# A change to a kernel

A Trainium2 kernel in raw Bass. Each change is traced through the code before it is run; then its result is given, and at the end why.

## The inputs

From the reference program:

~~~python
D_MODEL = 1024
BATCH = 1
SEQ = 256
DEPTH = 1
CHUNK = 64
N_MEM = 256
SB_HEADS = 8
SB_HEAD_DIM = 64
SB_WIDTH = SB_HEADS * SB_HEAD_DIM
SB_BLOCK = 128
CONV_CH = 256
CONV_WIDTH = 31
SSM_CH = 256
SSM_GROUP = 16
SSM_GROUPS = SSM_CH // SSM_GROUP
SSM_STATE = 64
MIX_WIDTH = SB_WIDTH + CONV_CH + SSM_CH
IN_PROJ = 3 * SB_WIDTH + 2 * CONV_CH + SSM_CH
XA_HEADS = 4
XA_HEAD_DIM = D_MODEL // XA_HEADS
XA_WIDTH = XA_HEADS * XA_HEAD_DIM
FFN_HIDDEN = ((int(math.ceil(8 * D_MODEL / 3)) + 255) // 256) * 256
EPS = 1e-6
CTX_LEN = 256
GRID_W = 64
ML_WIDTH = D_MODEL // 2
ML_HEADS = 4
ML_HEAD_DIM = ML_WIDTH // ML_HEADS
ML_CHUNK = 128
GLA_WIDTH = D_MODEL - ML_WIDTH
GLA_HEADS = 4
GLA_DV = GLA_WIDTH // GLA_HEADS
GLA_KEY_WIDTH = GLA_WIDTH // 2
GLA_DK = GLA_KEY_WIDTH // GLA_HEADS
GLA_RANK = 16
GLA_TAU = 16.0
GLA_CHUNK = 64
CONV_W = 3
MIX_WIDTH_2 = ML_WIDTH + GLA_WIDTH
P_TOTAL = sum(PROJ_WIDTHS)
PEER_HEADS = 8
PEER_NKEYS = 128
PEER_TOPK = 16
PEER_QDIM = 256
def setup_inputs(seed=0):
    out = dict(first_inputs(seed))
    for name, value in second_inputs(seed + 1).items():
        if name != "x":
            out[name + "_2"] = value
    return out
def setup_inputs(seed=0):
    import zlib
    import numpy as np
    out = dict(_drawn_inputs(seed))
    spreads = {}
    factors = {'norm_mix_g': 3.025,
     'sb_q_norm_g': 8.0,
     'sb_k_norm_g': 8.0,
     'conv_dw_b': 2.975,
     'conv_ln_g': 5.95,
     'conv_ln_b': 6.282,
     'ssm_lam_re': 8.0,
     'ssm_b_re': 2.695,
     'ssm_c_re': 2.701,
     'branch_norm_g': 3.648,
     'norm_xa_g': 8.0,
     'norm_mem_g': 8.0,
     'xa_q_norm_g': 8.0,
     'xa_k_norm_g': 8.0,
     'norm_ffn_g': 4.634,
     'ctx_2': 2.835,
     'b_mod_2': 4.27,
     'norm1_g_2': 8.0,
     'ml_norm_g_2': 200.0,
     'gla_lr_w2_2': 2.88,
     'gla_alpha_b_2': 21.824,
     'gla_norm_g_2': 41.558,
     'norm2_g_2': 64.0,
     'norm_f_g_2': 24.328,
     'c_ctx_2': 2.979,
     'ml_conv_w_2': 8.0}
    for name, (base, spread) in spreads.items():
        noise = np.random.default_rng([zlib.crc32(name.encode()), seed]).standard_normal(out[name].shape)
        drawn = base * np.exp(spread * noise) if base else spread * noise
        out[name] = jnp.asarray(drawn.astype(out[name].dtype))
    for name, factor in factors.items():
        out[name] = (out[name] * factor).astype(out[name].dtype)
    return out
~~~

## The kernel

This version passes the check below. Parts that the changes do not touch are left out, as marked.

~~~python
from contextlib import ExitStack
import concourse.bass as bass
from concourse import mybir
ALU = mybir.AluOpType
ACT = mybir.ActivationFunctionType
AX = mybir.AxisListType
F32 = mybir.dt.float32
U32 = mybir.dt.uint32
I32 = mybir.dt.int32
P = 128
D = 1024
KD = D // P
T = 256
TB = T // P
EPS = 1e-6
RING, SLOT = 6, 2048
BANKS = 4
SB_H, SB_D = 8, 64
SB_SCALE = SB_D ** -0.5
CW = 31
CLIP = 30.0
NEVER = -1e30
NS = 8
MAGIC = 12582912.0
PI_A, PI_B, PI_C = 6.28125, 0.0019350051879882812, 3.0199160505563e-07
TURN = 6.2831845
XH, XD = 4, 256
FH = 2816
FB = FH // P
MH = 4
GC = 64
NE = 128
PH, TOPK = 8, 16
COLS = {}
# ... lines 35 to 43 left out
NPAR = _at
class Products:
    def __init__(self):
        self.number, self.bank, self.takers, self.rank = {}, {}, {}, {}
        self.count, self.turn = 0, 0
        self.takes = {}
        self.in_bank = [None] * BANKS
    def add(self, key, takers, banked=True):
        assert key not in self.number, key
        self.number[key] = self.count
        self.count += 1
        self.takers[key] = takers
        before = None
# ... lines 57 to 65 left out
class Area:
    def __init__(self, ap, size):
        self.ap, self.size, self.at, self.top = ap, size, 0, 0
    def take(self, *shape, parts=P, dt=None):
        n = 1
        for s in shape:
            n *= s
        a = self.ap[0:parts, self.at:self.at + n]
        self.at += n
        assert self.at <= self.size, (self.at, self.size)
        if dt is not None:
            a = a.bitcast(dt)
        names = "abcde"[:len(shape)]
        if len(shape) > 1:
            a = a.rearrange(f"p ({' '.join(names)}) -> p {' '.join(names)}", **{n: s for n, s in zip(names, shape)})
        return a
def program(nc, d):
    plan = Products()
    items, released = [], []
    with ExitStack() as ctx:
        def sb(name, shape, dt=F32):
            t = ctx.enter_context(nc.sbuf_tensor(name, shape, dt))
            return t[tuple(slice(0, n) for n in shape)]
        def sem(name):
            return ctx.enter_context(nc.semaphore(name))
        ring = sb("ring", [P, RING, SLOT])
        x = sb("x", [P, KD, T])
        hh = sb("hh", [P, 2, KD, T])
        other, h = hh[:, 0], hh[:, 1]
        par = sb("par", [P, NPAR])
        ident = sb("ident", [P, P])
        ones = sb("ones", [P, P])
        iota = sb("iota", [P, P])
        idx = sb("idx", [P, 3, T])
        eps = sb("eps", [P, 1])
        mod = sb("mod", [P, 6, KD, 2])
        gain = sb("gain", [P, 3, KD])
        big = sb("big", [P, NE * T])
        ps = ctx.enter_context(nc.psum_tensor("ps", [P, 8, 512], F32))
        sums = ps[:, 4:8, :].rearrange("p b (h t) -> p (b h) t", t=T)
        def col(name, i=0, parts=P):
            at, n = COLS[name]
            assert i < n
            return par[0:parts, at + i:at + i + 1]
        def cols(name):
            at, n = COLS[name]
            return par[:, at:at + n]
# ... lines 113 to 198 left out
        pq = area.take(2 * PH, T)
# ... lines 200 to 208 left out
        side = area.take(2, TB, PH, TOPK, dt=U32)
        side_f = area.take(2, TB, PH, TOPK)
        hit = area.take(PH, TOPK, TOPK)
        keys3 = area.take(3, TB, PH, TOPK)
        bsum = area.take(TB, PH)
        g_all = big.rearrange("p (t e) -> p t e", e=NE)
        spare = other.rearrange("p k t -> p (k t)")
        hot = spare.rearrange("p (n s e) -> p n s e", n=8, s=2)
        std_f = spare[:, 4 * T:5 * T]
        act_e = spare[:, 0:2 * T].rearrange("p (n t) -> p n t", n=2)
        w_e = spare[:, 2 * T:4 * T].rearrange("p (n t) -> p n t", n=2)
        loaded = sem("inputs_loaded")
        in_ring = [sem(f"weights_in_slot{i}") for i in range(RING)]
        made = sem("product_made")
        drained = {"dve": sem("products_taken_by_vector"), "act": sem("products_taken_by_scalar")}
        chain = {n: sem(f"{n}_step_done") for n in ("dve", "act", "pool")}
        flags = {}
        def flag(name):
            if name not in flags:
                flags[name] = sem(name)
            return flags[name]
        def number(key):
            return plan.number[key] + 1
        class Steps:
            def __init__(self, eng, name):
                self.eng, self.name, self.n = eng, name, 0
                self.taken = 0
            def link(self, ins):
                self.n += 1
                ins.then_inc(chain[self.name], 1)
                self.eng.wait_ge(chain[self.name], self.n)
            def product(self, key):
                self.eng.wait_ge(made, number(key))
                return ps[:, plan.bank[key], :]
            def took(self, key, ins):
                self.taken += 1
                assert plan.rank[key, self.name] == self.taken, key
                ins.then_inc(drained[self.name], 1)
            def after(self, key, taker=None):
                for r in ([taker] if taker else plan.takers[key]):
                    self.eng.wait_ge(drained[r], plan.rank[key, r])
            def wait(self, name, n=1):
                self.eng.wait_ge(flag(name), n)
        block = ctx.enter_context(nc.Block())
        @block.tensor
        def _(pe):
            open_items = []
            def after(key, taker=None):
                for r in ([taker] if taker else plan.takers[key]):
                    pe.wait_ge(drained[r], plan.rank[key, r])
            def begin(key, *takers):
                before = plan.add(key, takers)
                if before is not None:
                    after(before)
                return ps[:, plan.bank[key], :]
            def weights(name, i, width=SLOT):
                n = len(items)
                items.append((name, i, width))
                released.append(None)
                open_items.append(n)
                pe.wait_ge(in_ring[n % RING], 16 * (n // RING + 1))
                return ring[:, n % RING, 0:width]
            def release():
                for n in open_items:
                    released[n] = plan.count
                open_items.clear()
            def mm(out, lhsT, rhs, start=True, stop=True):
                return nc.tensor.matmul(out, lhsT, rhs, start=start, stop=stop, skip_group_check=True)
            def project(key, takers, name, i, rhs, nk=KD, halves=2, n=T):
                bank = begin(key, *takers)
                w = weights(name, i, halves * nk * P).rearrange("p (m k c) -> p m k c", m=halves, k=nk)
                for m in range(halves):
                    for k in range(nk):
                        last = mm(bank[:, m * n:(m + 1) * n], w[:, m, k, :], rhs(k), k == 0, k == nk - 1)
                last.then_inc(made, 1)
                release()
            def total(key, parts, takers=("act",), n=T, ones_=None):
                bank = begin(key, *takers)
                for i, part in enumerate(parts):
                    last = mm(bank[:, 0:n], ones if ones_ is None else ones_, part, i == 0, i == len(parts) - 1)
                last.then_inc(made, 1)
            def tokens(key, takers, w, act, block_):
                bank = begin(key, *takers)
                for k in range(KD):
                    last = mm(bank, act[:, k, block_ * P:(block_ + 1) * P], w[k // 4][:, k % 4, :], k == 0, k == KD - 1)
                last.then_inc(made, 1)
# ... lines 295 to 304 left out
            last.then_inc(made, 1)
            pe.wait_ge(flag("h_ready"), 1)
            project("u", ("dve",), "w_in", 8, hk)
            after("b_t")
# ... lines 309 to 365 left out
            def scores(hd):
                rows = slice(64 * (hd % 2), 64 * (hd % 2) + 64)
                bank = begin(("z", hd), "dve")
                mm(bank[:, 0:T], qk[rows, 4 + hd // 2, 0:P], qk[rows, hd // 2, :])
                mm(bank[:, T:T + P], qk[rows, 4 + hd // 2, P:T], qk[rows, hd // 2, P:T]).then_inc(made, 1)
            def later(hd):
                pe.wait_ge(flag("softplus_ready"), 2 * (hd + 1))
                s = z_p[:, hd % 2, :]
                bank = begin(("later", hd), "dve")
                mm(bank[:, 0:T], lower, s[:, 0:T], True, False)
                mm(bank[:, P:T], ones, s[:, T:T + P], False, True)
                mm(bank[:, T:T + P], lower, s[:, T:T + P]).then_inc(made, 1)
            def weighted(pair):
                bank = begin(("o", pair), "act")
                for hd in (2 * pair, 2 * pair + 1):
                    pe.wait_ge(flag("sb_weights_ready"), hd + 1)
                    out = bank[64 * (hd % 2):64 * (hd % 2) + 64, :]
                    w = z_w[:, hd % 4, :]
                    vh = slice(SB_D * hd, SB_D * hd + SB_D)
                    mm(out[:, 0:T], v_sb[:, 0, vh], w[:, 0:T], True, False)
                    last = mm(out[:, P:T], v_sb[:, 1, vh], w[:, T:T + P], False, True)
                last.then_inc(made, 1)
# ... lines 388 to 428 left out
            def xa_scores(hd):
                pe.wait_ge(flag("xa_heads_ready"), hd + 1)
                bank = begin(("xs", hd), "dve", "act")
                for b in range(TB):
                    for j in range(2):
                        last = mm(bank[:, b * T:(b + 1) * T], xq[:, 2 * hd + j, b * P:(b + 1) * P], xk[:, 2 * hd + j, :],
                                  j == 0, j == 1)
                last.then_inc(made, 1)
# ... lines 437 to 476 left out
            pe.wait_ge(flag("other_ready"), 2)
            pe.wait_ge(flag("h_ready"), 4)
            def both(key, taker, w, m=P):
                bank = begin(key, taker)
                for k in range(KD):
                    last = mm(bank[0:m, :].rearrange("p (a t) -> p a t", a=2), w[:, k, :], hh[:, :, k, :], k == 0, k == KD - 1)
                last.then_inc(made, 1)
# ... lines 484 to 602 left out
            total("peer_sum", [sq[:, k, :] for k in range(KD)])
            pe.wait_ge(flag("h_ready"), 5)
            for i in range(PH):
                project(("pq", i), ("act",), "peer_wq", i, hk)
# ... lines 607 to 624 left out
            hot_ready, w_made, w_read = flag("one_hot_ready"), flag("expert_weights_made"), flag("expert_weights_read")
            def expert_weights(n, half, static):
                pe.wait_ge(hot_ready, n + 1)
                if not static:
                    pe.wait_ge(w_read, n - 1)
                for q in range(4):
                    last = mm(ps[:, half, q * NE:(q + 1) * NE], hot[:, 4 * half + q, 0, :], hot[:, 4 * half + q, 1, :])
                last.then_inc(w_made, 1)
            for half in range(2):
                expert_weights(half, half, True)
            with pe.Fori(1, T // 8) as i:
                for half in range(2):
                    expert_weights(2 * i + half, half, False)
            s_made, s_read = flag("activations_made"), flag("activations_read")
            e_ready, e_added = flag("weighted_ready"), flag("experts_added")
            pe.wait_ge(w_read, T // 4)
            def activations(c, q, n_use, static):
                slot = 2 * (q // 2)
                if q % 2 == 0:
                    pe.wait_ge(in_ring[slot], n_use(slot))
                if not (static and q < 2):
                    pe.wait_ge(s_read, c - 1)
                w = ring[:, slot, :].rearrange("p (m k e) -> p m k e", m=2, k=KD)
                for k in range(KD):
                    last = mm(ps[:, q % 2, 0:T], w[:, q % 2, k, :], h[:, k, :], k == 0, k == KD - 1)
                last.then_inc(s_made, 1)
            def add_experts(c, q, n_use, first_=False):
                slot = 2 * (q // 2) + 1
                if q % 2 == 0:
                    pe.wait_ge(in_ring[slot], n_use(slot))
                pe.wait_ge(e_ready, c + 1)
                w = ring[:, slot, (q % 2) * D:(q % 2 + 1) * D]
                for m in range(KD):
                    last = mm(sums[:, m, :], w[:, m * P:(m + 1) * P], w_e[:, q % 2, :], first_ and m % 2 == 0, False)
                last.then_inc(e_added, 1)
            before = {s_: 16 * len([n for n in range(len(items)) if n % RING == s_]) for s_ in range(4)}
            for q in range(4):
                activations(q, q, lambda s_: before[s_] + 16, True)
                if q:
                    add_experts(q - 1, q - 1, lambda s_: before[s_] + 16, q == 1)
            with pe.Fori(1, NE // 4) as i:
                use = lambda s_: 16 * i + (before[s_] + 16)
                for q in range(4):
                    activations(4 * i + q, q, use, False)
                    add_experts(4 * i + (q - 1), (q - 1) % 4, use)
            add_experts(NE - 1, 3, None)
            pe.wait_ge(flag("squares_ready"), 12)
            total("final_sum", [h[:, k, :] for k in range(KD)])
        @block.sync
        def _(sp):
            sp.dma_start(par[:, :], d["par"]).then_inc(loaded, 16)
            sp.dma_start(ssb, d["ssm_bc"]).then_inc(flag("ssm_bc_loaded"), 16)
            sp.dma_start(x[:, :, :], d["x"]).then_inc(flag("x_loaded"), 16)
            sp.dma_start(other, d["mem"]).then_inc(flag("mem_loaded"), 16)
            for n, (name, i, width) in enumerate(items):
                if (name, i) == ("xa_wo", 0):
                    sp.wait_ge(made, number(("xv", 1, 1)))
                    sp.dma_start(other, d["ctx"]).then_inc(flag("ctx_loaded"), 16)
                if n >= RING:
                    sp.wait_ge(made, released[n - RING])
                sp.dma_start(ring[:, n % RING, 0:width], d[name][i]).then_inc(in_ring[n % RING], 16)
            last_in = {s_: max(n for n in range(len(items)) if n % RING == s_) for s_ in range(4)}
            s_made, e_added = flag("activations_made"), flag("experts_added")
            def load_experts(pair, p):
                sp.dma_start(ring[:, 2 * p, :], d["peer_u"][pair]).then_inc(in_ring[2 * p], 16)
            def load_outputs(pair, p):
                sp.dma_start(ring[:, 2 * p + 1, :], d["peer_v"][pair]).then_inc(in_ring[2 * p + 1], 16)
            for p in range(2):
                sp.wait_ge(made, released[last_in[2 * p]])
                load_experts(p, p)
                sp.wait_ge(made, released[last_in[2 * p + 1]])
                load_outputs(p, p)
            with sp.Fori(1, NE // 4) as i:
                for p in range(2):
                    sp.wait_ge(s_made, 4 * i + (2 * p - 2))
                    load_experts(2 * i + p, p)
                    sp.wait_ge(e_added, 4 * i + (2 * p - 2))
                    load_outputs(2 * i + p, p)
            sp.wait_ge(flag("output_ready"), 1)
            sp.dma_start(d["out"], x).then_inc(flag("stored"), 16)
            sp.wait_ge(flag("stored"), 16)
        @block.vector
        def _(dve):
            v = nc.vector
# ... lines 709 to 712 left out
            def rounded_off(out, f, tmp):
                link(v.tensor_scalar(tmp, f, MAGIC, None, ALU.add))
                link(v.tensor_scalar(tmp, tmp, MAGIC, None, ALU.subtract))
                link(v.tensor_tensor(out, f, tmp, ALU.subtract))
            def reciprocal_std(key, n=T, at=0):
                s.after(key, "act")
                r = std[:, at, 0:n]
                link(v.reciprocal(r, r))
                return r
# ... lines 722 to 774 left out
            for k in range(KD):
                last = v.scalar_tensor_tensor(h[:, k, :], x[:, k, :], col("mix_g", k), r, ALU.mult, ALU.mult)
            last.then_inc(flag("h_ready"), 1)
            bank = s.product("u")
            s.took("u", v.tensor_copy(u.rearrange("p a t -> p (a t)"), bank))
# ... lines 780 to 811 left out
            for j in range(CW):
                for a in range(2):
# ... lines 814 to 818 left out
                    ins.then_inc(flag("taps_done"), 1)
                    dve.wait_ge(flag("taps_done"), max(1, 2 * j + a))
            for g in range(6):
                bank = s.product(("mod", g))
# ... lines 823 to 853 left out
            def logits(hd):
                bank = s.product(("z", hd))
                s.took(("z", hd), v.tensor_scalar(z_s[:, hd % 2, :], bank[:, 0:384], SB_SCALE, None, ALU.mult))
                s.after(("z", hd))
                v.tensor_scalar(z_e[:, hd % 2, :], z_s[:, hd % 2, :], CLIP, None, ALU.min).then_inc(flag("z_clipped"), 1)
            def softplus(hd):
                s.wait("z_log_ready", hd + 1)
                v.tensor_tensor(z_p[:, hd % 2, :], z_s[:, hd % 2, :], z_e[:, hd % 2, :], ALU.max)\
                    .then_inc(flag("z_max_ready"), 1)
            def exponents(hd):
                bank = s.product(("later", hd))
                if hd >= 4:
                    dve.wait_ge(made, number(("o", (hd - 4) // 2)))
                s.took(("later", hd), v.tensor_tensor(z_w[:, hd % 4, :], z_s[:, hd % 2, :], bank[:, 0:384],
                                                           ALU.subtract))
                s.after(("later", hd))
# ... lines 870 to 891 left out
            def add_to_x(key, i):
                bank = s.product((key, i))
                two = x[:, 2 * i:2 * i + 2, :].rearrange("p a t -> p (a t)")
                s.took((key, i), v.tensor_tensor(two, two, bank, ALU.add))
            for i in range(4):
                add_to_x("mix_out", i)
            def normed(key, src, dst, gain, at):
                r = reciprocal_std(key, T, at)
                for k in range(KD):
                    last = v.scalar_tensor_tensor(dst[:, k, :], src[:, k, :], col(gain, k), r, ALU.mult, ALU.mult)
                return last
# ... lines 903 to 917 left out
            def top(hd):
                bank = s.product(("xs", hd)).rearrange("p (b t) -> p b t", b=2)
                s.took(("xs", hd), v.tensor_reduce(xs[:, hd, 0:2], bank, AX.X, ALU.max))
                s.after(("xs", hd), "dve")
                v.tensor_scalar(xs[:, hd, 2:4], xs[:, hd, 0:2], -1.0 / 16, None, ALU.mult).then_inc(flag("xa_max_ready"), 1)
            def shares(hd):
                s.after(("xs", hd), "act")
                link(v.reciprocal(xs[:, hd, 6:8], xs[:, hd, 4:6]))
                for b in range(TB):
                    last = v.tensor_scalar(xp[:, hd % 2, b, :], xp[:, hd % 2, b, :], xs[:, hd, 6 + b:7 + b], None, ALU.mult)
                last.then_inc(flag("xa_probs_ready"), 1)
            def outputs(hd):
                bank = s.product(("xo", hd))
                s.took(("xo", hd), v.tensor_copy(xo[:, 2 * hd:2 * hd + 2, :].rearrange("p a t -> p (a t)"), bank))
# ... lines 932 to 939 left out
            def modulated(key, src, dst, which, at, g_, shift, done):
                r = reciprocal_std(key, T, at)
                for k in range(KD):
                    last = v.scalar_tensor_tensor(dst[:, k, :], src[:, k, :], gain[:, g_, k:k + 1], r, ALU.mult, ALU.mult)
                link(last)
                for k in range(KD):
                    last = v.tensor_scalar(dst[:, k, :], dst[:, k, :], mod[:, shift, k, which:which + 1], None, ALU.add)
                last.then_inc(flag(done), 1)
# ... lines 948 to 999 left out
            def running(dst, src, r, part, backwards, op, initial, by):
                lo, hi = part
                a, b = dst[r, lo:hi], src[r, lo:hi]
                if backwards:
                    a, b = a[:, ::-1], b[:, ::-1]
                return v.tensor_tensor_scan(a, one(r) if by is None else b, b, initial, *op)
# ... lines 1006 to 1059 left out
            def decays(hd):
                for dr in range(2):
                    bank = s.product(("row", hd, dr))
                    s.after(("row", hd, dr), "act")
                    r = 32 * dr + hd
                    for b in range(4):
                        last = v.tensor_scalar(dec[:, hd % 2, dr, b, :], bank[:, 0:T], gcol[:, b, r:r + 1], 0.0,
                                               ALU.add, ALU.min)
                    s.took(("row", hd, dr), last)
# ... lines 1069 to 1148 left out
            NONE = -3.0e38
            def top16(values, indices, src, rest):
                link(v.max(values[:, 0:8], src))
                v.max_index(indices[:, 0:8], values[:, 0:8], src)
                link(v.match_replace(rest, values[:, 0:8], src, NONE))
                link(v.max(values[:, 8:16], rest))
                return v.max_index(indices[:, 8:16], values[:, 8:16], rest)
# ... lines 1156 to 1181 left out
                link(v.tensor_reduce(bsum[:, b], w3, AX.X, ALU.add))
                link(v.reciprocal(bsum[:, b], bsum[:, b]))
                v.tensor_tensor(w3, w3, bsum[:, b].unsqueeze(2).broadcast_to([P, PH, TOPK]), ALU.mult)\
                    .then_inc(flag("picked"), 1)
            s.after(("keys3", 0), "act")
            s.after(("keys3", 1), "act")
            hot_ready, w_made = flag("one_hot_ready"), flag("expert_weights_made")
            def one_hot(t, half):
                for q in range(4):
                    at = t + q
                    k1, k2, wt = (idx[:, i, bass.ds(at, 1)] for i in range(3))
                    v.tensor_scalar(hot[:, 4 * half + q, 0, :], iota, k1, wt, ALU.is_equal, ALU.mult)
                    last = v.tensor_scalar(hot[:, 4 * half + q, 1, :], iota, k2, None, ALU.is_equal)
                last.then_inc(hot_ready, 1)
            for half in range(2):
                one_hot(4 * half, half)
            with dve.Fori(1, T // 8) as i:
                for half in range(2):
                    dve.wait_ge(w_made, 2 * i + (half - 1))
                    one_hot(8 * i + 4 * half, half)
            s_read, e_ready, e_added = flag("activations_read"), flag("weighted_ready"), flag("experts_added")
            dve.wait_ge(w_made, T // 4)
            def weighted(c, q, static):
                dve.wait_ge(s_read, c + 1)
                if not (static and q < 2):
                    dve.wait_ge(e_added, c - 1)
                v.tensor_tensor(w_e[:, q % 2, :], act_e[:, q % 2, :], g_all[:, :, bass.ds(c, 1)].rearrange("p t o -> p (t o)"),
                                ALU.mult).then_inc(e_ready, 1)
            dve.wait_ge(flag("expert_weights_read"), T // 4)
            for q in range(4):
                weighted(q, q, True)
            with dve.Fori(1, NE // 4) as i:
                for q in range(4):
                    weighted(4 * i + q, q, False)
            dve.wait_ge(e_added, NE)
            for k in range(KD):
                last = v.scalar_tensor_tensor(x[:, k, :], sums[:, k, :], mod[:, 5, k, 0:1], x[:, k, :], ALU.mult, ALU.add)
            last.then_inc(flag("x_final"), 1)
            s.after("final_sum", "act")
            r = std_f
# ... lines 1222 to 1226 left out
        def _(act):
            a_ = nc.scalar.activation
            s = Steps(act, "act")
            def squares(dst, src):
                return a_(dst, src, ACT.Square)
            def std_of(key, count, n=T, at=0):
                bank = s.product(key)
                s.took(key, a_(std[:, at, 0:n], bank[:, 0:n], ACT.Sqrt, bias=eps[:, :], scale=1.0 / count))
            def copy_out(key, dst, src=None, scale=1.0):
                bank = s.product(key)
                s.took(key, a_(dst, bank if src is None else src(bank), ACT.Copy, scale=scale))
            def halves(bank):
                return bank.rearrange("p (a t) -> p a t", a=2)
# ... lines 1240 to 1267 left out
            s.after(("qk", 3), "act")
            a_(sm[:, 21, 0:1], sm[:, 0, 0:1], ACT.Copy).then_inc(flag("squares_ready"), 1)
            s.wait("h_ready")
            for i in range(4):
                if i >= 2:
# ... lines 1273 to 1286 left out
            def log1p_exp(hd):
                s.wait("z_clipped", hd + 1)
                z = z_e[:, hd % 2, :]
                s.link(a_(z, z, ACT.Exp))
                a_(z, z, ACT.Ln, bias=1.0).then_inc(flag("z_log_ready"), 1)
            def exp_weights(hd):
                s.wait("exponents_masked", 2 * (hd + 1))
                w = z_w[:, hd % 4, :]
                a_(w, w, ACT.Exp).then_inc(flag("sb_weights_ready"), 1)
            def heads_out(pair):
                bank = s.product(("o", pair))
                a_(mixed[:, pair, :], bank[:, 0:T], ACT.Copy)
                s.took(("o", pair), squares(sq[:, pair, :], bank[:, 0:T]))
# ... lines 1300 to 1308 left out
            s.after(("o", SB_H // 2 - 1), "act")
            a_(sm[:, 21, 0:1], sm[:, 0, 0:1], ACT.Copy).then_inc(flag("branch_squares_ready"), 1)
            std_of("ssm_sum", 256, T, 0)
            std_of("conv_sum", 256, T, 1)
            s.wait("mixed_ready", 1)
            std_of("sb_sum", 512, T, 0)
            s.wait("mem_loaded", 16)
            squares(sq, other).then_inc(flag("squares_ready"), 1)
            s.wait("mixed_ready", 3)
            std_of("mem_sum", D, T, 0)
# ... lines 1319 to 1321 left out
            def heads_raw(key, i, dst):
                bank = s.product((key, i))
                a_(dst[:, 2 * i:2 * i + 2, :], halves(bank), ACT.Copy)
                s.took((key, i), squares(sq[:, 2 * i:2 * i + 2, :], halves(bank)))
            for i in range(4):
                heads_raw("xk", i, xk)
            s.after(("xk", 3), "act")
            a_(xs[:, 0, 0:1], eps[:, :], ACT.Copy).then_inc(flag("squares_ready"), 1)
            for n in range(2):
                for b in range(TB):
                    copy_out(("xv", n, b), xv[:, b, 512 * n:512 * n + 512])
            s.wait("h_ready", 2)
            for hd in range(XH):
                if hd >= 2:
# ... lines 1336 to 1339 left out
            s.after(("xq", 3), "act")
            a_(xs[:, 0, 0:1], eps[:, :], ACT.Copy).then_inc(flag("squares_ready"), 1)
            s.wait("xk_scaled", 4)
            for hd in range(XH):
# ... lines 1344 to 1346 left out
            def exps(hd):
                s.wait("xa_max_ready", hd + 1)
                if hd >= 2:
                    act.wait_ge(made, number(("xpt", hd - 2)))
                bank = s.product(("xs", hd))
                for b in range(TB):
                    last = a_(xp[:, hd % 2, b, :], bank[:, b * T:(b + 1) * T], ACT.Exp, bias=xs[:, hd, 2 + b:3 + b],
                              scale=1.0 / 16, accum_out=xs[:, hd, 4 + b:5 + b])
                s.took(("xs", hd), last)
            exps(0)
            for hd in range(XH):
                if hd + 1 < XH:
                    exps(hd + 1)
                if hd >= 2:
                    act.wait_ge(made, number(("xo", hd - 2)))
                copy_out(("xpt", hd), xpt[:, hd % 2, :, :], halves)
            s.after(("xa_out", 3), "dve")
            squares(sq, x[:, :, :]).then_inc(flag("squares_ready"), 1)
            std_of("ffn_sum", D, T, 0)
            s.wait("ctx_loaded", 16)
            squares(sq, other).then_inc(flag("squares_ready"), 1)
            std_of("ctx_sum", D, T, 1)
            for j in range(FB):
# ... lines 1370 to 1372 left out
                s.took(("ffn", j), a_(f_e[:, j % 2, :], bank[:, 0:T], ACT.Silu))
            act.wait_ge(made, number("ctx_sum"))
            s.after(("ffn_out", FB // 2 - 1), "dve")
            act.dma_start(lr_w, d["lr_w"]).then_inc(flag("lr_loaded"), 16)
# ... lines 1377 to 1414 left out
            def exps_of_decays(hd):
                for dr in range(2):
                    bank = s.product(("row", hd, dr))
                    if hd >= 2:
                        s.after(("mn", hd - 2, dr), "dve")
                    s.took(("row", hd, dr), a_(floor[:, hd % 2, dr, :], bank[:, T:], ACT.Copy))
                    s.after(("row", hd, dr), "dve")
                    e = dec[:, hd % 2, dr]
                    a_(e, e, ACT.Exp).then_inc(flag("decays_ready"), 1)
# ... lines 1424 to 1448 left out
                if i >= 2:
                    s.wait("mix2_ready", i - 1)
                std_of(("mix2_sum", i), P, 512, i % 2)
            s.after(("mix2_out", 3), "dve")
            squares(sq, x[:, :, :]).then_inc(flag("squares_ready"), 1)
            std_of("peer_sum", D, T, 0)
            for i in range(PH):
                copy_out(("pq", i), pq[:, 2 * i:2 * i + 2, :], halves)
            for b in range(TB):
                for g in range(4):
                    copy_out(("psc", b, g), psc[:, b, 4 * g:4 * g + 4, :].rearrange("p j e -> p (j e)"))
            for b in range(TB):
                s.wait("best_ready", b + 1)
# ... lines 1462 to 1465 left out
            def keep_weights(t, n, half):
                act.wait_ge(w_made, n + 1)
                a_(g_all[:, bass.ds(t, 4), :], ps[:, half, :].rearrange("p (t e) -> p t e", e=NE), ACT.Copy).then_inc(w_read, 1)
            with act.Fori(0, T // 8) as i:
                for half in range(2):
                    keep_weights(8 * i + 4 * half, 2 * i + half, half)
            s_made, s_read, e_ready = flag("activations_made"), flag("activations_read"), flag("weighted_ready")
            act.wait_ge(w_read, T // 4)
            def activate(c, q, static):
                act.wait_ge(s_made, c + 1)
                if not (static and q < 2):
                    act.wait_ge(e_ready, c - 1)
                a_(act_e[:, q % 2, :], ps[:, q % 2, 0:T], ACT.Gelu).then_inc(s_read, 1)
            for q in range(4):
                activate(q, q, True)
            with act.Fori(1, NE // 4) as i:
                for q in range(4):
                    activate(4 * i + q, q, False)
            s.wait("x_final")
            squares(h, x[:, :, :]).then_inc(flag("squares_ready"), 1)
            bank = s.product("final_sum")
            s.took("final_sum", a_(std_f, bank[:, 0:T], ACT.Sqrt, bias=eps[:, :], scale=1.0 / D))
        @block.gpsimd
        def _(pool):
# ... lines 1490 to 1513 left out
            for i in range(2):
                link(g.tensor_scalar(rot[:, i], trig[:, i], MAGIC, None, ALU.add))
                link(g.tensor_scalar(rot[:, i], rot[:, i], MAGIC, None, ALU.subtract))
                g.tensor_tensor(trig[:, i], trig[:, i], rot[:, i], ALU.subtract).then_inc(flag("turns_ready"), 1)
            def before_query(tile, name, fill=0.0):
                for at in (0, T):
                    t = tile[:, at:at + P]
                    g.affine_select(t, t, pattern=[[1, P]], compare_op=ALU.is_gt, fill=fill, base=0,
                                    channel_multiplier=-1).then_inc(flag(name), 1)
            def mask_softplus(hd):
                s.wait("z_max_ready", hd + 1)
                before_query(z_p[:, hd % 2, :], "softplus_ready")
# ... lines 1526 to 1537 left out
            def seen(t, sign, base, n, name):
                g.affine_select(t, t, pattern=[[sign, n]], compare_op=ALU.is_ge, fill=0.0, base=base,
                                channel_multiplier=-sign).then_inc(flag(name), 1)
            for hd in range(MH):
# ... lines 1542 to 1547 left out
                seen(e[:, 1, 3, :], -1, P, T, "decays_masked")
            pool.wait_ge(made, number(("mn", MH - 1, 1)))
            g.memset(att, 0.0).then_inc(flag("att_zeroed"), 1)
            s.wait("att_zeroed")
# ... lines 1552 to 1562 left out
def blocks(w):
    k, n = w.shape
    return w.reshape(k // P, P, n // 256, 2, P).transpose(2, 1, 3, 0, 4).reshape(n // 256, P, -1)
def rows(w, k):
    kk, n = w.shape
    return w.reshape(kk // (P * k), k, P, n).transpose(0, 2, 1, 3).reshape(-1, P, k * n)
def features(a):
    t, f = a.shape
    return a.T.reshape(f // P, P, t).transpose(1, 0, 2)
def lay_out(i):
# ... lines 1573 to 1576 left out
    two = lambda a: np.concatenate([a, a]).reshape(P, 1)
    def gate_bias(a, kind):
        out = np.zeros((P, 1), np.float32)
        for dr in range(2):
            out[32 * dr:32 * dr + MH, 0] = a.reshape(2, 2, MH)[dr, kind]
        return out
# ... lines 1583 to 1620 left out
        for kind in range(2):
# ... lines 1622 to 1625 left out
    for dr in range(2):
        lr[16 * dr:16 * dr + 16, dr] = i["gla_lr_w2_2"][0][dr]
    o["lr_w"] = lr
    o["w2_out"] = blocks(i["w_out_2"][0])
    o["peer_wq"] = blocks(i["peer_wq_2"][0])
    o["peer_keys"] = i["peer_keys_2"][0].reshape(2 * PH, NE, P).transpose(2, 0, 1).reshape(1, P, -1)
    o["peer_u"] = i["peer_u_2"][0].reshape(NE, NE // 2, 2, KD, P).transpose(1, 4, 2, 3, 0).reshape(NE // 2, P, -1)
    o["peer_v"] = i["peer_v_2"][0].reshape(NE, NE // 2, 2 * D).transpose(1, 0, 2)
    return {n: np.ascontiguousarray(a) for n, a in o.items()}
def kernel(**inputs):
    import numpy as _np
    import concourse.bacc as _bacc
    from concourse import mybir as _mybir
    from concourse.bass_utils import run_bass_kernel_spmd as _run
    nc = _bacc.Bacc("TRN2", target_bir_lowering=False, num_devices=1)
    arrays, d = {}, {}
    for name, a in lay_out({n: _np.asarray(a) for n, a in inputs.items()}).items():
        arrays[f"in_{name}"] = a
        d[name] = nc.dram_tensor(f"in_{name}", a.shape, _mybir.dt.from_np(a.dtype), kind="ExternalInput").ap()
    d["out"] = nc.dram_tensor("out_0", (P, KD, T), _mybir.dt.float32, kind="ExternalOutput").ap()
    program(nc, d)
    r = _run(nc, [arrays], core_ids=[0])
    return _np.ascontiguousarray(r.results[0]["out_0"].transpose(1, 0, 2).reshape(D, T).T)[None]
~~~

## The check

Each version is built for the chip and then run in the instruction-level simulator with its race detector on. The run must end, and the outputs must be finite and agree with the reference within bounds. A version can fail by a data race, a semaphore race, a deadlock, NaN or inf, wrong values, a read of memory that it has not written, or a refusal by the build. The simulator fills memory that was never written with NaN and refuses most reads of bytes that still belong to an earlier tile. The race detector takes semaphore waits and drains, with what follows from them, as order. Queue order serves between TensorE's matmuls and transposes, except in the row-tile case below; on another engine it does not order a compute instruction's write after an earlier compute instruction's read, whatever the distance. It also counts as data races, when nothing orders them, two engines on one PSUM bank and 32-partition quadrant, reads included; two matmuls from different row tiles of one tiling mode into one bank and quadrant; and two Pool instructions in which different Q7 cores both read or both write the same 16 partitions, the cores being counted from each operand's start partition. A wait on an engine's compute instruction covers its earlier compute instructions. Most reads of SBUF or PSUM bytes last written under another tensor's name are refused, padding included.

## Change 1, to the kernel above

~~~diff
--- before.py
+++ after.py
@@ -5,6 +5,7 @@
 ACT = mybir.ActivationFunctionType
 AX = mybir.AxisListType
 F32 = mybir.dt.float32
+F32R = mybir.dt.float32r
 U32 = mybir.dt.uint32
 I32 = mybir.dt.int32
 P = 128
@@ -88,19 +89,25 @@
             return t[tuple(slice(0, n) for n in shape)]
         def sem(name):
             return ctx.enter_context(nc.semaphore(name))
-        ring = sb("ring", [P, RING, SLOT])
         x = sb("x", [P, KD, T])
-        hh = sb("hh", [P, 2, KD, T])
-        other, h = hh[:, 0], hh[:, 1]
         par = sb("par", [P, NPAR])
-        ident = sb("ident", [P, P])
         ones = sb("ones", [P, P])
-        iota = sb("iota", [P, P])
-        idx = sb("idx", [P, 3, T])
         eps = sb("eps", [P, 1])
         mod = sb("mod", [P, 6, KD, 2])
         gain = sb("gain", [P, 3, KD])
         big = sb("big", [P, NE * T])
+        shapes = {"ring": [P, RING, SLOT], "hh": [P, 2, KD, T], "tables": [P, 2, P], "idx": [P, 3, T]}
+        def views(prefix, dt):
+            with ExitStack() as place:
+                handles = {n: place.enter_context(nc.sbuf_tensor(prefix + n, shape, dt)) for n, shape in shapes.items()}
+            return {n: t[tuple(slice(0, w) for w in shapes[n])] for n, t in handles.items()}
+        whole, split = views("", F32), views("split_", F32R)
+        ring = whole["ring"]
+        hh = whole["hh"]
+        other, h = hh[:, 0], hh[:, 1]
+        tables = whole["tables"]
+        ident, iota = tables[:, 0], tables[:, 1]
+        idx = whole["idx"]
         ps = ctx.enter_context(nc.psum_tensor("ps", [P, 8, 512], F32))
         sums = ps[:, 4:8, :].rearrange("p b (h t) -> p (b h) t", t=T)
         def col(name, i=0, parts=P):
@@ -212,11 +219,17 @@
         keys3 = area.take(3, TB, PH, TOPK)
         bsum = area.take(TB, PH)
         g_all = big.rearrange("p (t e) -> p t e", e=NE)
-        spare = other.rearrange("p k t -> p (k t)")
-        hot = spare.rearrange("p (n s e) -> p n s e", n=8, s=2)
-        std_f = spare[:, 4 * T:5 * T]
-        act_e = spare[:, 0:2 * T].rearrange("p (n t) -> p n t", n=2)
-        w_e = spare[:, 2 * T:4 * T].rearrange("p (n t) -> p n t", n=2)
+        half_slots = ring.rearrange("p s (n w) -> p (s n) w", n=2)
+        hot = half_slots[:, 8:10, :].rearrange("p a w -> p (a w)").rearrange("p (n s e) -> p n s e", n=8, s=2)
+        u_tile, v_tile = half_slots[:, 0:4, :], half_slots[:, 4:8, :]
+        split_slots = split["ring"].rearrange("p s (n w) -> p (s n) w", n=2)
+        u_high, v_high = split_slots[:, 8:10, :], split_slots[:, 10:12, :]
+        u_low, v_low = split_slots[:, 0:4, :], split_slots[:, 4:8, :]
+        h_high, h_low = split["hh"][:, 0], split["hh"][:, 1]
+        act_e = idx[:, 0:2, :]
+        w_low = split["idx"][:, 0:2, :]
+        w_high = [split["idx"][:, 2, :], split["tables"].rearrange("p a b -> p (a b)")]
+        std_f = idx[:, 0, :]
         loaded = sem("inputs_loaded")
         in_ring = [sem(f"weights_in_slot{i}") for i in range(RING)]
         made = sem("product_made")
@@ -229,6 +242,8 @@
             return flags[name]
         def number(key):
             return plan.number[key] + 1
+        def emptied(slot):
+            return released[max(n for n in range(len(items)) if n % RING == slot)]
         class Steps:
             def __init__(self, eng, name):
                 self.eng, self.name, self.n = eng, name, 0
@@ -637,37 +652,39 @@
                     expert_weights(2 * i + half, half, False)
             s_made, s_read = flag("activations_made"), flag("activations_read")
             e_ready, e_added = flag("weighted_ready"), flag("experts_added")
+            u_split, v_split = flag("u_split"), flag("v_split")
             pe.wait_ge(w_read, T // 4)
-            def activations(c, q, n_use, static):
-                slot = 2 * (q // 2)
-                if q % 2 == 0:
-                    pe.wait_ge(in_ring[slot], n_use(slot))
+            pe.wait_ge(flag("h_split"), 1)
+            def split_mm(out, high, low, rhs_high, rhs_low, first_, last_):
+                mm(out, high, rhs_high, first_, False)
+                mm(out, high, rhs_low, False, False)
+                return mm(out, low, rhs_high, False, last_)
+            def activations(c, q, static):
+                pe.wait_ge(u_split, c + 1)
                 if not (static and q < 2):
                     pe.wait_ge(s_read, c - 1)
-                w = ring[:, slot, :].rearrange("p (m k e) -> p m k e", m=2, k=KD)
                 for k in range(KD):
-                    last = mm(ps[:, q % 2, 0:T], w[:, q % 2, k, :], h[:, k, :], k == 0, k == KD - 1)
+                    e = slice(k * P, (k + 1) * P)
+                    last = split_mm(ps[:, q % 2, 0:T], u_high[:, q % 2, e], u_low[:, q, e], h_high[:, k, :], h_low[:, k, :],
+                                    k == 0, k == KD - 1)
                 last.then_inc(s_made, 1)
-            def add_experts(c, q, n_use, first_=False):
-                slot = 2 * (q // 2) + 1
-                if q % 2 == 0:
-                    pe.wait_ge(in_ring[slot], n_use(slot))
+            def add_experts(c, q, first_=False):
+                pe.wait_ge(v_split, c + 1)
                 pe.wait_ge(e_ready, c + 1)
-                w = ring[:, slot, (q % 2) * D:(q % 2 + 1) * D]
                 for m in range(KD):
-                    last = mm(sums[:, m, :], w[:, m * P:(m + 1) * P], w_e[:, q % 2, :], first_ and m % 2 == 0, False)
+                    e = slice(m * P, (m + 1) * P)
+                    last = split_mm(sums[:, m, :], v_high[:, q % 2, e], v_low[:, q, e], w_high[q % 2], w_low[:, q % 2, :],
+                                    first_ and m % 2 == 0, False)
                 last.then_inc(e_added, 1)
-            before = {s_: 16 * len([n for n in range(len(items)) if n % RING == s_]) for s_ in range(4)}
             for q in range(4):
-                activations(q, q, lambda s_: before[s_] + 16, True)
+                activations(q, q, True)
                 if q:
-                    add_experts(q - 1, q - 1, lambda s_: before[s_] + 16, q == 1)
+                    add_experts(q - 1, q - 1, q == 1)
             with pe.Fori(1, NE // 4) as i:
-                use = lambda s_: 16 * i + (before[s_] + 16)
                 for q in range(4):
-                    activations(4 * i + q, q, use, False)
-                    add_experts(4 * i + (q - 1), (q - 1) % 4, use)
-            add_experts(NE - 1, 3, None)
+                    activations(4 * i + q, q, False)
+                    add_experts(4 * i + (q - 1), (q - 1) % 4)
+            add_experts(NE - 1, 3)
             pe.wait_ge(flag("squares_ready"), 12)
             total("final_sum", [h[:, k, :] for k in range(KD)])
         @block.sync
@@ -683,23 +700,19 @@
                 if n >= RING:
                     sp.wait_ge(made, released[n - RING])
                 sp.dma_start(ring[:, n % RING, 0:width], d[name][i]).then_inc(in_ring[n % RING], 16)
-            last_in = {s_: max(n for n in range(len(items)) if n % RING == s_) for s_ in range(4)}
             s_made, e_added = flag("activations_made"), flag("experts_added")
-            def load_experts(pair, p):
-                sp.dma_start(ring[:, 2 * p, :], d["peer_u"][pair]).then_inc(in_ring[2 * p], 16)
-            def load_outputs(pair, p):
-                sp.dma_start(ring[:, 2 * p + 1, :], d["peer_v"][pair]).then_inc(in_ring[2 * p + 1], 16)
-            for p in range(2):
-                sp.wait_ge(made, released[last_in[2 * p]])
-                load_experts(p, p)
-                sp.wait_ge(made, released[last_in[2 * p + 1]])
-                load_outputs(p, p)
+            for q in range(4):
+                sp.wait_ge(made, emptied(q // 2))
+                sp.dma_start(u_tile[:, q, :], d["peer_u"][q]).then_inc(flag(f"u_in{q}"), 16)
+            for q in range(4):
+                sp.wait_ge(made, emptied(2 + q // 2))
+                sp.dma_start(v_tile[:, q, :], d["peer_v"][q]).then_inc(flag(f"v_in{q}"), 16)
             with sp.Fori(1, NE // 4) as i:
-                for p in range(2):
-                    sp.wait_ge(s_made, 4 * i + (2 * p - 2))
-                    load_experts(2 * i + p, p)
-                    sp.wait_ge(e_added, 4 * i + (2 * p - 2))
-                    load_outputs(2 * i + p, p)
+                for q in range(4):
+                    sp.wait_ge(s_made, 4 * i + (q - 3))
+                    sp.dma_start(u_tile[:, q, :], d["peer_u"][4 * i + q]).then_inc(flag(f"u_in{q}"), 16)
+                    sp.wait_ge(e_added, 4 * i + (q - 3))
+                    sp.dma_start(v_tile[:, q, :], d["peer_v"][4 * i + q]).then_inc(flag(f"v_in{q}"), 16)
             sp.wait_ge(flag("output_ready"), 1)
             sp.dma_start(d["out"], x).then_inc(flag("stored"), 16)
             sp.wait_ge(flag("stored"), 16)
@@ -1185,6 +1198,10 @@
                     .then_inc(flag("picked"), 1)
             s.after(("keys3", 0), "act")
             s.after(("keys3", 1), "act")
+            s.wait("h_high_ready")
+            dve.wait_ge(made, number(("pq", PH - 1)))
+            v.tensor_tensor(h_low, h, other, ALU.subtract).then_inc(flag("h_split"), 1)
+            dve.wait_ge(made, emptied(RING - 2))
             hot_ready, w_made = flag("one_hot_ready"), flag("expert_weights_made")
             def one_hot(t, half):
                 for q in range(4):
@@ -1200,19 +1217,36 @@
                     dve.wait_ge(w_made, 2 * i + (half - 1))
                     one_hot(8 * i + 4 * half, half)
             s_read, e_ready, e_added = flag("activations_read"), flag("weighted_ready"), flag("experts_added")
-            dve.wait_ge(w_made, T // 4)
+            def low_of(kind, c, q):
+                tile, high, low = (u_tile, u_high, u_low) if kind == "u" else (v_tile, v_high, v_low)
+                dve.wait_ge(flag(kind + "_high_ready"), c + 1)
+                v.tensor_tensor(low[:, q, :], tile[:, q, :], high[:, q % 2, :].bitcast(F32), ALU.subtract)\
+                    .then_inc(flag(kind + "_split"), 1)
             def weighted(c, q, static):
+                a, g_ = act_e[:, q % 2, :], g_all[:, :, bass.ds(c, 1)].rearrange("p t o -> p (t o)")
                 dve.wait_ge(s_read, c + 1)
                 if not (static and q < 2):
                     dve.wait_ge(e_added, c - 1)
-                v.tensor_tensor(w_e[:, q % 2, :], act_e[:, q % 2, :], g_all[:, :, bass.ds(c, 1)].rearrange("p t o -> p (t o)"),
-                                ALU.mult).then_inc(e_ready, 1)
+                v.tensor_tensor(w_high[q % 2], a, g_, ALU.mult)
+                v.tensor_tensor(a, a, g_, ALU.mult).then_inc(flag("whole_weighted"), 1)
+                dve.wait_ge(flag("whole_weighted"), c + 1)
+                v.tensor_tensor(w_low[:, q % 2, :], a, w_high[q % 2].bitcast(F32), ALU.subtract).then_inc(e_ready, 1)
+            def experts(i, static, last_=False):
+                for q in range(4):
+                    c = 4 * i + q
+                    weighted(c, q, static)
+                    if not (last_ and q >= 2):
+                        low_of("u", c + 2, (q + 2) % 4)
+                    if not (last_ and q >= 3):
+                        low_of("v", c + 1, (q + 1) % 4)
+            low_of("u", 0, 0)
+            low_of("u", 1, 1)
+            low_of("v", 0, 0)
             dve.wait_ge(flag("expert_weights_read"), T // 4)
-            for q in range(4):
-                weighted(q, q, True)
-            with dve.Fori(1, NE // 4) as i:
-                for q in range(4):
-                    weighted(4 * i + q, q, False)
+            experts(0, True)
+            with dve.Fori(1, NE // 4 - 1) as i:
+                experts(i, False)
+            experts(NE // 4 - 1, False, True)
             dve.wait_ge(e_added, NE)
             for k in range(KD):
                 last = v.scalar_tensor_tensor(x[:, k, :], sums[:, k, :], mod[:, 5, k, 0:1], x[:, k, :], ALU.mult, ALU.add)
@@ -1452,6 +1486,8 @@
             s.after(("mix2_out", 3), "dve")
             squares(sq, x[:, :, :]).then_inc(flag("squares_ready"), 1)
             std_of("peer_sum", D, T, 0)
+            s.wait("h_ready", 5)
+            a_(h_high, h[:, :, :], ACT.Copy).then_inc(flag("h_high_ready"), 1)
             for i in range(PH):
                 copy_out(("pq", i), pq[:, 2 * i:2 * i + 2, :], halves)
             for b in range(TB):
@@ -1470,17 +1506,32 @@
                 for half in range(2):
                     keep_weights(8 * i + 4 * half, 2 * i + half, half)
             s_made, s_read, e_ready = flag("activations_made"), flag("activations_read"), flag("weighted_ready")
-            act.wait_ge(w_read, T // 4)
-            def activate(c, q, static):
-                act.wait_ge(s_made, c + 1)
+            e_added = flag("experts_added")
+            act.wait_ge(w_made, T // 4)
+            def high_of(kind, i, c, q, static):
+                tile, high, used = (u_tile, u_high, s_made) if kind == "u" else (v_tile, v_high, e_added)
+                act.wait_ge(flag(f"{kind}_in{q % 4}"), 16 * i + 16 * (q // 4 + 1))
                 if not (static and q < 2):
-                    act.wait_ge(e_ready, c - 1)
-                a_(act_e[:, q % 2, :], ps[:, q % 2, 0:T], ACT.Gelu).then_inc(s_read, 1)
-            for q in range(4):
-                activate(q, q, True)
-            with act.Fori(1, NE // 4) as i:
+                    act.wait_ge(used, c - 1)
+                a_(high[:, q % 2, :], tile[:, q % 4, :], ACT.Copy).then_inc(flag(kind + "_high_ready"), 1)
+            def activate(i, static, last_=False):
                 for q in range(4):
-                    activate(4 * i + q, q, False)
+                    c = 4 * i + q
+                    act.wait_ge(s_made, c + 1)
+                    if not (static and q < 2):
+                        act.wait_ge(e_added, c - 1)
+                    a_(act_e[:, q % 2, :], ps[:, q % 2, 0:T], ACT.Gelu).then_inc(s_read, 1)
+                    if not (last_ and q >= 2):
+                        high_of("u", i, c + 2, q + 2, static)
+                    if not (last_ and q >= 3):
+                        high_of("v", i, c + 1, q + 1, static)
+            high_of("u", 0, 0, 0, True)
+            high_of("u", 0, 1, 1, True)
+            high_of("v", 0, 0, 0, True)
+            activate(0, True)
+            with act.Fori(1, NE // 4 - 1) as i:
+                activate(i, False)
+            activate(NE // 4 - 1, False, True)
             s.wait("x_final")
             squares(h, x[:, :, :]).then_inc(flag("squares_ready"), 1)
             bank = s.product("final_sum")
@@ -1629,8 +1680,8 @@
     o["w2_out"] = blocks(i["w_out_2"][0])
     o["peer_wq"] = blocks(i["peer_wq_2"][0])
     o["peer_keys"] = i["peer_keys_2"][0].reshape(2 * PH, NE, P).transpose(2, 0, 1).reshape(1, P, -1)
-    o["peer_u"] = i["peer_u_2"][0].reshape(NE, NE // 2, 2, KD, P).transpose(1, 4, 2, 3, 0).reshape(NE // 2, P, -1)
-    o["peer_v"] = i["peer_v_2"][0].reshape(NE, NE // 2, 2 * D).transpose(1, 0, 2)
+    o["peer_u"] = i["peer_u_2"][0].reshape(NE, NE, KD, P).transpose(1, 3, 2, 0).reshape(NE, P, -1)
+    o["peer_v"] = i["peer_v_2"][0].reshape(NE, NE, D).transpose(1, 0, 2)
     return {n: np.ascontiguousarray(a) for n, a in o.items()}
 def kernel(**inputs):
     import numpy as _np
~~~

### Trace

1. The diff in order.
   - `F32R` is added.
   - `ring`, `hh`, `tables` (holding `ident` and `iota`) and `idx` are allocated twice inside a closing `ExitStack`. One set is F32 under plain names; the other is F32R under `split_` names at the same place.
   - `hot` moves to slot 4. `u_tile` and `u_low` cover slots 0-1, `v_tile` and `v_low` slots 2-3, `u_high` slot 4 and `v_high` slot 5.
   - `h_high` and `h_low` are `split["hh"][:, 0]` and `[:, 1]`. `act_e`, `w_low` and `w_high` lie in `idx` and `tables`; `std_f` is `idx[:, 0, :]`.
   - `emptied(slot)` is added.
   - PE: each expert product becomes three F32R matmuls, gated by `u_split`, `v_split` and `h_split`.
   - SP: one DMA per expert tile, on `u_in{q}` and `v_in{q}`.
   - DVE: `h_low`, `low_of` and a three-instruction `weighted`.
   - ACT: `h_high`, `high_of` and `activate`.
   - Host: `peer_u` and `peer_v` are laid out per expert row.

2. Space. The four shapes sum to the same bytes as the old `ring`, `hh`, `ident`+`iota` and `idx`, and the second set reuses the first's place once that stack closes. `ctx` allocations come before them; the only later one printed is PSUM. Whether the left-out lines allocate more SBUF cannot be told.

3. Layout. A `u_tile` entry is 1024 floats, which is KD × 128. `peer_u` reshaped to (NE, NE, KD, P) and transposed (1,3,2,0) gives row, partition, k, expert, so `u_high[:, q % 2, k*128:(k+1)*128]` is [feature, expert]. `peer_v` row c is [expert, D]. Both agree with `g_all[:, :, c]`. Values are consistent: high·high + high·low + low·high.

4. SP counts. In the loop at i=1, q=0, u waits for `s_made` ≥ 1, so tile 0 is used; v waits for `e_added` ≥ 1. At i=31, q=3, u waits for 124, that is tile 123 in the same entry. ACT's wait at i=1, q+2=4 is 16+16·2=48, the third load of `u_in0`, which is row 8. There c=6 and c+2=8, so it agrees. At the first trip, `high_of("u",0,0,0)` waits for 16. Only one load per semaphore is outstanding, because the next one needs the tile's product, whose chain began with that wait. These counts close.

5. Could the engines deadlock? Take c=5.
   - PE `activations(5)` needs `u_split` 6, which DVE makes after `weighted(3)`, from ACT's high made after `activate(3)`.
   - `add_experts(4)` needs `v_split` 5 (after `weighted(4)`) and `e_ready` 5.
   - ACT's `high_of("v", …, 5)` waits for `e_added` 4, that is add 3, which PE issues before add 4.
   - `activate(5)` waits for `e_added` 4.
   Every wait points to older work. At the tail, `last_` drops u 128, 129 and v 128. No cycle results.

6. Slot handover. DVE begins `hot` after `dve.wait_ge(made, emptied(RING - 2))`, so slot 4's last weights are read. `u_high` overwrites `hot` after ACT's `act.wait_ge(w_made, T // 4)`, by which PE has read every `hot`. `iota` and `idx` are overwritten by DVE after `expert_weights_read` reaches 64. That count follows the products, which follow the one-hots.

7. Under which name are bytes written and read? The check refuses most reads of bytes last written under another tensor's name. In the loops:
   - `u_tile` is written by DMA as `ring` and read by ACT and DVE as `ring`.
   - `u_high` is written as `split_ring`, then read by PE and, through `.bitcast(F32)`, by DVE as `split_ring`.
   - `u_low` is written and read as `split_ring`, then overwritten by DMA as `ring`.
   - `act_e` is written as `idx`, read as `idx`, then overwritten by `w_low` as `split_idx`, which PE reads.
   - `w_high` is read back with `.bitcast(F32)` of the split view.
   All of these keep one name from write to read.

8. The same question for `hh`. ACT writes `a_(h_high, h[:, :, :], ACT.Copy)`, where `h_high` is `split["hh"][:, 0]`, tensor `split_hh`. DVE then runs `s.wait("h_high_ready")` and `v.tensor_tensor(h_low, h, other, ALU.subtract)`. `other` is `hh[:, 0]` with `hh = whole["hh"]`, tensor `hh`. The bytes coincide, which is the intent: h minus its rounded part. Their last writer used the name `split_hh`, and the wait guarantees that this write comes first. No line writes `other` as `hh` in between. The operand is not `h_high.bitcast(F32)`, the form used for the other three residuals. By the check's rule this read is refused on every schedule. The operand `h` was last written as `hh`, so it is sound.

9. Order around that instruction. `h_low` overwrites `h` in place, element by element, after `made` reaches the last `pq`, so PE has finished reading `h`; ACT's read of `h` is ordered by `h_high_ready`. Only the name of `other` is at fault.

10. DVE neighbours in `weighted`. `v.tensor_tensor(w_high[q % 2], a, g_, ALU.mult)` reads `a`; the next line, `v.tensor_tensor(a, a, g_, ALU.mult)`, writes `a`. No wait stands between them, since the wait on `whole_weighted` comes afterwards. Queue order on the Vector engine does not order a write after an earlier read for the detector, so nothing orders this pair, first met at c=0. The third instruction is covered: its wait names the second instruction and, with it, the earlier first one. The Trainium skill's Vector engine page speaks of a drain between operations but warns that it does not make data visible; the detector's stated rule counts either way.

11. Remaining places. `act_e` is rewritten by ACT for c≥2 after `e_added` c-1, so `w_low` of c-2 has been read by PE. PSUM: PE writes bank q%2 after `s_read` c-1, and ACT reads it after `s_made`, so they never meet there. Banks 4-7 are read by DVE only after `e_added` reaches NE. At the end ACT writes `h` as `hh` and PE's `final_sum` reads it as `hh`; `std_f` stays under `idx`. The matmul operands are all F32R on both sides.

12. Weighing. One fault stands: the read of `other` after a write under `split_hh`; the write of `a` in `weighted` is unordered too. The first is certain and lies in the set-up before the one-hots; the second is reached only after the whole expert-weight loop. The forecast is a refused read of bytes that hold another tensor's data, with a data race as the alternative.

Verdict before the run: it reads memory that it has not written, or goes out of bounds (chance of passing: 5 in 100).

### Result

The version read memory that it had not written, or went out of bounds.

~~~text
RuntimeError: Attempt to read data for sbuf tensor hh (id: 14) accessed memory that's potentially conflicting with
  - split_hh (line 102, 
~~~

## Trying a fix

Step 8 found this fault: the message's tensor `hh` is operand `other`, and `split_hh` is its last writer's name. The message is cut after "line 102, ". The repair reads `h_high.bitcast(F32)`. A wait for step 10's pair on `a` is added too.

~~~diff
--- before.py
+++ after.py
@@ -1201,5 +1201,5 @@
             s.wait("h_high_ready")
             dve.wait_ge(made, number(("pq", PH - 1)))
-            v.tensor_tensor(h_low, h, other, ALU.subtract).then_inc(flag("h_split"), 1)
+            v.tensor_tensor(h_low, h, h_high.bitcast(F32), ALU.subtract).then_inc(flag("h_split"), 1)
             dve.wait_ge(made, emptied(RING - 2))
             hot_ready, w_made = flag("one_hot_ready"), flag("expert_weights_made")
@@ -1228,5 +1228,6 @@
                 if not (static and q < 2):
                     dve.wait_ge(e_added, c - 1)
-                v.tensor_tensor(w_high[q % 2], a, g_, ALU.mult)
+                v.tensor_tensor(w_high[q % 2], a, g_, ALU.mult).then_inc(flag("high_weighted"), 1)
+                dve.wait_ge(flag("high_weighted"), c + 1)
                 v.tensor_tensor(a, a, g_, ALU.mult).then_inc(flag("whole_weighted"), 1)
                 dve.wait_ge(flag("whole_weighted"), c + 1)
~~~

The residual of `h` now reads the bytes under the name that wrote them, as the other three residuals do. `high_weighted` rises once per expert, so the wait for `c + 1` closes on the instruction just before it and orders the write of `a` after its read. The patch adds one semaphore and no memory. The risk left is a fault the early stop hid, in the loops or in a left-out line; a pass is likelier. Chance of passing: 77 in 100.

The patched version passed the check.

The pass confirms that the refused read is gone and that the added counts close; the patched version was not run on a chip. The first hunk reads the same bytes after the same wait, only under the name that wrote them, so it quiets the check and leaves the computed values as they were. The wait on `high_weighted` orders the write of `a` after the earlier read. Both hunks ran together, and no run showed a race on `a`. The rest of the change is kept.

## Why change 1 failed

The check's rule decides it: most reads of bytes last written under another tensor's name are refused, however well they are ordered, and this read of `other` is one of them. Before the change `hh` was the only name of its bytes. A chip would likely be unharmed (not run): the Trainium skill's SBUF page describes an operand as a start address with steps and counts, and the semaphore already orders the write first.

The trace in hindsight. The forecast was right, and step 8 decided it. Step 5 is false in "`v_split` 5 (after `weighted(4)`)": `low_of("v", c + 1, …)` makes v 4 after `weighted(3)`; the deadlock argument still holds. Step 6 is incomplete in "`iota` and `idx` are overwritten by DVE": ACT's `act_e` also overwrites `idx[:, 0:2, :]`, after `s_made`, which follows PE's `w_read` wait, so it is ordered. By the check's stated rule the pair of step 10 is unordered, but no run shows a race on it. Step 2 left unseen allocations open; the patched version builds.

To carry over. When two tensors are laid over the same bytes, check for each read that the last writer used the same tensor's name; where it used the other, read through a view of that other tensor, with a bitcast if the dtype differs, as `high[:, q % 2, :].bitcast(F32)` does here.
